# Two-layer dual-attention block followed by two-layer modulated two-stream block

A Trainium2 kernel in Tile, and a series of changes to it. Each change is traced through the code, then its result is given.

The kernel records its work as `Unit` objects in four streams: `sx` and `sh` for the two token streams, `sat` for attention, and `smod` for the modulation products. `plan` walks each stream in list order, picks the head unit with the smallest `(start, s.prio)`, and the last loop calls the unit functions in that order under `tc.manual_schedule()`. Projection and FFN weights arrive in three `raw` slots, are split by ScalarE and VectorE into high and low `F32R` parts in five `hl` slots, and are multiplied by TensorE as three matmuls per product into PSUM. Large working tiles share tags such as `A0`, `B1`, `y1`, `wt` and `p`, so one slot serves different stages in turn. Unit dependences constrain the emission order, and Tile supplies the semaphores and hands out the slots.

## The inputs

The reference program's inputs, by name, type and shape:

~~~text
x: float32 [1, 256, 1024]
norm1_g: float32 [2, 1024]
w_in: float32 [2, 1024, 3584]
ret_norm_g: float32 [2, 512]
sb_norm_g: float32 [2, 512]
w_out: float32 [2, 1024, 1024]
norm2_g: float32 [2, 1024]
w_gate: float32 [2, 1024, 2816]
w_up: float32 [2, 1024, 2816]
w_down: float32 [2, 2816, 1024]
final_g: float32 [1024]
c_2: float32 [1, 1024]
ctx_2: float32 [1, 256, 1024]
c_ctx_2: float32 [1024]
w_mod_2: float32 [2, 1024, 9216]
b_mod_2: float32 [2, 9216]
norm_pre_2: float32 [2, 3, 1024]
norm_post_2: float32 [2, 3, 1024]
ffn_w_gate_2: float32 [2, 2, 1024, 2816]
ffn_w_up_2: float32 [2, 2, 1024, 2816]
ffn_w_down_2: float32 [2, 2, 2816, 1024]
w_in_2: float32 [2, 1024, 2560]
w_out_2: float32 [2, 1024, 1024]
gmlp_v_gain_2: float32 [2, 4, 64]
gmlp_w_s_2: float32 [2, 4, 128, 128]
gmlp_b_s_2: float32 [2, 4, 128]
diff_lambda_2: float32 [2, 4, 64]
diff_subln_2: float32 [2, 128]
swa_sink_2: float32 [2, 4]
~~~

## The kernel

This version passes the check below. Parts that the changes do not touch are left out, as marked.

~~~python
import math
from contextlib import ExitStack
import numpy as np
import concourse.bass as bass
import concourse.tile as tile
from concourse import mybir
from concourse._compat import with_exitstack
F32 = mybir.dt.float32
F32R = mybir.dt.float32r
I32 = mybir.dt.int32
AF = mybir.ActivationFunctionType
ALU = mybir.AluOpType
AX = mybir.AxisListType
PSUM = bass.MemoryType.PSUM
P = 128
D = 1024
S = 256
KT = D // P
DEPTH = 2
DFF = 2816
NJ = DFF // P
EPS = 1e-6
NMOD = 9
IN1 = 3584
GC = 256
GW = 1024
R_SLOTS = 5
RAW_SLOTS = 3
LOOK = 12000.0
DIST = 2
MM = 112.0
MM5 = 215.0
XMODE = "ps"
MM4 = 432.0
C_ID = 0
C_ONE = 128
N_BASE = 256
C_COS1 = 0
C_SIN1 = 256
N_ROPE1 = 512
C_TRI = 0
C_VALID = 128
C_NEG = 256
C_ONED = 384
N_SB1 = 512
C_COS2 = 0
C_SIN2 = 256
C_ROT2 = 512
C_BAND = 640
N_C2 = 1152
N_DEC = 4 * 384
TABLES = (("base", N_BASE), ("rope1", N_ROPE1), ("sb1", N_SB1), ("c2", N_C2), ("dec", N_DEC))
def const_tables():
# ... lines 54 to 70 left out
    col = np.tile(np.arange(64, dtype=f), S // 64)
# ... lines 72 to 75 left out
    c2[:, C_COS2:C_COS2 + S] = np.tile(np.cos(ang2), (2, 1))
    c2[:, C_SIN2:C_SIN2 + S] = np.tile(np.sin(ang2), (2, 1))
# ... lines 78 to 92 left out
    return {"tab_" + n: a for n, a in t.items()}
class Gran:
    def __init__(self, ap, kind):
        self.ap, self.kind = ap, kind
        self.left = 0
        self.idx = None
        self.start = None
        self.hl = None
class Unit:
    def __init__(self, pe, fn, grans, deps, stream):
        self.pe, self.fn, self.grans, self.deps, self.stream = pe, fn, grans, deps, stream
        self.start = self.end = None
class Stream(list):
    __hash__ = object.__hash__
    def __init__(self, name, prio):
        super().__init__()
        self.name, self.prio = name, prio
    def add(self, pe, fn, grans=(), deps=()):
        u = Unit(pe, fn, tuple(grans), tuple(deps), self)
        for g in u.grans:
            g.left += 1
        self.append(u)
        return u
def plan(streams, r_slots):
    pos = {s: 0 for s in streams}
    t = 0.0
    order, grans = [], []
    left = {}
    avail = 4000.0
    gready = []
    gfree = []
    while any(pos[s] < len(s) for s in streams):
        best = None
        for s in streams:
# ... lines 127 to 131 left out
            for d, lat in u.deps:
# ... lines 133 to 135 left out
                start = max(start, d.end + lat)
            if not ok:
                continue
            n_new = 0
            rdy = avail
            for g in u.grans:
# ... lines 142 to 151 left out
                else:
                    start = max(start, gready[g.idx])
            if not ok:
                continue
            key = (start, s.prio)
            if best is None or key < best[0]:
                best = (key, s, u, start)
        assert best is not None, [(s.name, pos[s], len(s)) for s in streams]
        _, s, u, start = best
        pos[s] += 1
# ... lines 162 to 168 left out
                gready.append(avail)
                gfree.append(None)
                g.start = start
                left[g.idx] = g.left
                grans.append(g)
            left[g.idx] -= 1
        u.start = start
        u.end = start + u.pe
        for g in u.grans:
            if left[g.idx] == 0:
                gfree[g.idx] = u.end
        t = u.end
        order.append(u)
    return order, grans
@with_exitstack
def tile_two_blocks(ctx: ExitStack, tc, io, out):
    nc = tc.nc
    V, A, PE, G = nc.vector, nc.scalar, nc.tensor, nc.gpsimd
    ctx.enter_context(tc.manual_schedule())
    cpool = ctx.enter_context(tc.tile_pool(name="cpool", bufs=1))
    raw_p = ctx.enter_context(tc.tile_pool(name="raw_p", bufs=RAW_SLOTS))
    hl_p = ctx.enter_context(tc.tile_pool(name="hl_p", bufs=R_SLOTS))
    wk = ctx.enter_context(tc.tile_pool(name="wk", bufs=1))
    sm = ctx.enter_context(tc.tile_pool(name="sm", bufs=4))
    ps_mm = ctx.enter_context(tc.tile_pool(name="ps_mm", bufs=8, space=PSUM))
    cst = cpool.tile([P, N_BASE], F32, name="cst")
    ident = cst[:, C_ID:C_ID + 128]
    onec = cst[:, C_ONE:C_ONE + 128]
    dr = ctx.enter_context(tc.tile_pool(name="dr", bufs=1, space=bass.MemoryType.DRAM))
    res = [wk.tile([P, 2, D], F32, name=f"res{c}") for c in range(2)]
    X, H = 0, 1
    vecs = cpool.tile([P, 320], F32, name="vecs")
    V_N1, V_N2, V_FIN, V_RET, V_SB, V_SUB = 0, 16, 32, 40, 48, 56
    V_C, V_PRE, V_POST, V_BM = 58, 74, 122, 170
    sc = cpool.tile([P, 2, KT], F32, name="sc")
    modt = [cpool.tile([P, 72, 2], F32, name=f"modt{l}") for l in range(DEPTH)]
    gain = [[cpool.tile([P, 3, KT], F32, name=f"gain{l}{c}") for c in range(2)] for l in range(DEPTH)]
    coefd = [dr.tile([48, P], F32, name=f"coefd{l}") for l in range(DEPTH)]
    lamt = cpool.tile([P, DEPTH], F32, name="lamt")
    sinkt = cpool.tile([P, DEPTH, 4], F32, name="sinkt")
    subg = cpool.tile([P, DEPTH], F32, name="subg")
# ... lines 210 to 214 left out
    def t2k(shape, name):
        return wk.tile(shape, F32, tag="t2k", name=name, bufs=4)
    def t1k(shape, name):
        return wk.tile(shape, F32, tag="t1k", name=name, bufs=4)
    def at_ps(shape, name):
        return ps_mm.tile(shape, F32, tag="mm", name=name)
    def mm_ps(shape, name):
        return ps_mm.tile(shape, F32, tag="mm", name=name)
    def st_ps(name):
        return ps_mm.tile([P, 512], F32, tag="mm", name=name)
    WIDTH = {"m": P, "k": GC, "row": 512}
    def wsl(g, part, k, c0, n):
        w = WIDTH[g.kind]
        return g.hl[:, part, k * w + c0:k * w + c0 + n]
    def mm3(ps, lh, ll, rh, rl, first, last):
        PE.matmul(ps, lh, rh, start=first, stop=False)
        PE.matmul(ps, lh, rl, start=False, stop=False)
        PE.matmul(ps, ll, rh, start=False, stop=last)
    def proj(ps, g, y):
        for k in range(KT):
            mm3(ps, wsl(g, 0, k, 0, P), wsl(g, 1, k, 0, P), y[:, 0, k, :], y[:, 1, k, :],
                k == 0, k == KT - 1)
    def proj_t(ps, gp, y):
        for b in range(2):
            for k in range(KT):
                g = gp[k // 4]
                mm3(ps[:, b, :], y[:, 0, k, b * P:(b + 1) * P], y[:, 1, k, b * P:(b + 1) * P],
                    wsl(g, 0, k % 4, 0, GC), wsl(g, 1, k % 4, 0, GC), k == 0, k == KT - 1)
    def rsqrt_small(v):
        n = v.shape[1]
        y = sm.tile([P, 16], F32, tag="rs_y", name="rs_y")[:, :n]
        a = sm.tile([P, 16], F32, tag="rs_a", name="rs_a")[:, :n]
        vh = sm.tile([P, 16], F32, tag="rs_h", name="rs_h")[:, :n]
# ... lines 248 to 261 left out
    def rstd_from(ps, n, inv):
        v = sm.tile([P, 16], F32, tag="rs_v", name="rs_v")[:, :n]
        V.tensor_scalar(v, ps, inv, EPS, op0=ALU.mult, op1=ALU.add)
        return rsqrt_small(v)
    def bcast(rb, y):
        for j in range(y.shape[1]):
            PE.matmul(rb[:, j * P:(j + 1) * P], y[:, j:j + 1].to_broadcast([P, P]), ident,
                      start=True, stop=True)
    def sq_piece(c, b, e, src):
        if b == 0 and e == 0:
            ssq[c] = sm.tile([P, 2, 2], F32, tag=f"ssq{c}", name="ssq", bufs=2)
        A.activation(t2k([P, 512], "sq"), src, AF.Square, accum_out=ssq[c][:, b, e:e + 1])
    def rpiece(c, b, e):
        return res[c][:, b, e * 512:(e + 1) * 512]
    def rstd_tok(c):
        v = sm.tile([P, 16], F32, tag="rs_v", name="rs_v")[:, :2]
        V.tensor_add(v, ssq[c][:, :, 0], ssq[c][:, :, 1])
        V.tensor_scalar(v, v, 1.0 / D, EPS, op0=ALU.mult, op1=ALU.add)
        return rsqrt_small(v)
    def pre_units(st, c, gain_of, shift_of, deps):
        box = {}
        def head():
            r = rstd_tok(c)
            z = wk.tile([P, 2, D], F32, tag=f"A{c}", name=f"z{c}")
# ... lines 286 to 290 left out
        def tr(i):
            def fn():
                if i == 0:
                    ytile[c] = wk.tile([P, 2, KT, S], F32R, tag=f"y{c}", name=f"y{c}")
                y, z = ytile[c], box["z"]
                ps = mm_ps([P, 2, S], "mm_y")
                for j in range(2):
                    k = 2 * i + j
                    for b in range(2):
                        PE.transpose(ps[:, j, b * P:(b + 1) * P], z[:, b, k * P:(k + 1) * P], ident)
                for j in range(2):
                    k = 2 * i + j
                    if shift_of is None:
                        A.activation(y[:, 0, k, :], ps[:, j, :], AF.Copy, scale=gain_of(k))
                        V.scalar_tensor_tensor(y[:, 1, k, :], ps[:, j, :], gain_of(k), y[:, 0, k, :],
                                               op0=ALU.mult, op1=ALU.subtract)
                    else:
                        A.activation(y[:, 0, k, :], ps[:, j, :], AF.Identity, bias=shift_of(k), scale=gain_of(k))
                        t = t1k([P, S], "t")
                        V.scalar_tensor_tensor(t, ps[:, j, :], gain_of(k), y[:, 0, k, :],
                                               op0=ALU.mult, op1=ALU.subtract)
                        V.tensor_scalar_add(y[:, 1, k, :], t, shift_of(k))
# ... lines 313 to 319 left out
        def fn():
            r = rstd_tok(c)
            for b in range(2):
                for e in range(2):
                    t = t2k([P, 512], "t2")
                    V.scalar_tensor_tensor(t, fo[c][b][e], r[:, b:b + 1], ctab[c][:, e * 512:(e + 1) * 512],
                                           op0=ALU.mult, op1=ALU.mult)
                    V.tensor_add(rpiece(c, b, e), rpiece(c, b, e), t)
                    sq_piece(c, b, e, rpiece(c, b, e))
        return st.add(0, fn, deps=deps)
    def coef_unit(st, l, c, j):
        def fn():
            ctab[c] = wk.tile([P, D], F32, tag=f"coef{c}", name=f"coef{c}")
            r = (c * 3 + j) * 8
            G.dma_start(ctab[c], coefd[l][r:r + 8, :].rearrange("k p -> (k p)").unsqueeze(0).to_broadcast([P, D]))
        st.add(0, fn, deps=[(mod_done[l], 3000.0)])
    def row_units(st, c, gp, src_of, first, last, mode, deps):
        u = None
        order = ((0, 0), (0, 1), (1, 0), (1, 1)) if last else ((0, 0), (1, 0), (0, 1), (1, 1))
        for n_, (b, e) in enumerate(order):
            def fn(b=b, e=e, n_=n_):
                if first and n_ == 0:
                    if mode == "sb":
                        t = wk.tile([P, 2, D], F32, tag=f"A{c}", name=f"fo{c}")
                        fo[c] = [[t[:, x, y * 512:(y + 1) * 512] for y in range(2)] for x in range(2)]
                    else:
                        fo[c] = [[None, None], [None, None]]
                if mode == "sb":
                    ps = mm_ps([P, 512], "mm_r")
                else:
                    if first:
                        fo[c][b][e] = mm_ps([P, 512], "mm_f")
                    ps = fo[c][b][e]
                op, cl = (True, True) if mode == "sb" else (first, last)
                for k in range(2):
                    xh, xl = (t[:, b * P:(b + 1) * P] for t in src_of(k))
                    mm3(ps, xh, xl, wsl(gp[e], 0, k, 0, 512), wsl(gp[e], 1, k, 0, 512),
                        op and k == 0, cl and k == 1)
                if mode == "sb":
                    if first:
                        A.copy(fo[c][b][e], ps)
                    else:
                        V.tensor_add(fo[c][b][e], fo[c][b][e], ps)
                elif mode == "res" and last:
                    V.tensor_add(rpiece(c, b, e), rpiece(c, b, e), ps)
                if last:
                    sq_piece(c, b, e, rpiece(c, b, e) if mode == "res" else fo[c][b][e])
            u = st.add(6 * MM5, fn, grans=[gp[e]], deps=deps if n_ == 0 else ())
        return u
    def ffn(st, c, gg, gu, gd, mode, dep, pace):
        abox = {}
        cols = {}
        def col(j):
            def fn():
                y = ytile[c]
                ps = mm_ps([P, 2, S], "mm_c")
                proj(ps[:, 0, :], gg[j], y)
                proj(ps[:, 1, :], gu[j], y)
                sg = t1k([P, S], "sg")
                A.activation(sg, ps[:, 0, :], AF.Silu)
                a = t1k([P, S], "a")
                V.tensor_mul(a, sg, ps[:, 1, :])
                if j == 0:
                    abox["t"] = wk.tile([P, 4, 2, S], F32R, tag=f"B{c}", name=f"a{c}")
                hl = abox["t"][:, j % 4]
                A.copy(hl[:, 0, :], a)
                V.tensor_sub(hl[:, 1, :], a, hl[:, 0, :])
                abox[j] = hl
            cols[j] = st.add(48 * MM, fn, grans=[gg[j], gu[j]], deps=[dep] if j == 0 else ())
            pace.append(cols[j])
        def row(s):
            def src(k):
                t = abox[2 * s + k]
                return t[:, 0, :], t[:, 1, :]
            return row_units(st, c, gd[s], src, s == 0, s == NJ // 2 - 1, mode,
                             [(cols[2 * s + 1], 2200.0)])
        for j in range(NJ):
            col(j)
            if j >= 2 and j % 2 == 0:
                row(j // 2 - 1)
        return row(NJ // 2 - 1)
    def load_m(ap, n):
        return [Gran(ap[:, i * P:(i + 1) * P].rearrange("(k p) n -> p k n", p=P), "m") for i in range(n)]
    def load_k(ap, n):
        return [[Gran(ap[512 * e:512 * (e + 1), i * GC:(i + 1) * GC].rearrange("(k p) n -> p k n", p=P), "k")
                 for e in range(2)] for i in range(n)]
    def load_rows(ap, n):
        return [[Gran(ap[i * GC:(i + 1) * GC, 512 * e:512 * (e + 1)].rearrange("(k p) n -> p k n", p=P), "row")
                 for e in range(2)] for i in range(n)]
    def load_mix(ap, n, kcols):
        return [load_k(ap[:, i * GC:(i + 1) * GC], 1)[0] if i in kcols else load_m(ap[:, i * GC:(i + 1) * GC], 2)
                for i in range(n)]
    sx = Stream("x", 2)
    sh = Stream("h", 0)
    sat = Stream("att", 1)
    smod = Stream("mod", -1)
    tok = {}
    T1 = {}
    pace0, pace1 = [], []
    def start0():
        nc.sync.dma_start(cst, io["tab_base"])
        for b in range(2):
            nc.sync.dma_start(res[X][:, b, :], io["x"][0, b * P:(b + 1) * P, :])
        for n, tag in (("rope1", "kc"), ("sb1", "vc"), ("dec", "B1")):
            T1[n] = wk.tile([P, dict(TABLES)[n]], F32, tag=tag, name="tab_" + n)
            G.dma_start(T1[n], io["tab_" + n])
        rows = t2k([P, 4, P], "rows")
        r0, r1, r2, r3 = (rows[:, i, :] for i in range(4))
        def ld(r, at, src, n):
            G.dma_start(r[at:at + n, :], src)
# ... lines 430 to 459 left out
    def start2():
# ... lines 461 to 464 left out
        sl = sm.tile([P, DEPTH, 2], F32, tag="sl", name="sl", bufs=1)
        V.tensor_reduce(sl, pr, axis=AX.X, op=ALU.add)
        el = sm.tile([P, DEPTH, 2], F32, tag="el", name="el", bufs=1)
        A.activation(el, sl, AF.Exp)
        for l in range(DEPTH):
            li = 0.8 - 0.6 * math.exp(-0.3 * l)
            V.scalar_tensor_tensor(lamt[:, l:l + 1], el[:, l, 0:1], li, el[:, l, 1:2],
                                   op0=ALU.add, op1=ALU.subtract)
            V.tensor_scalar_mul(subg[:, l:l + 1], vecs[:, V_SUB + l:V_SUB + l + 1], 1.0 - li)
    sx.add(0, start0)
    u_s1 = sx.add(4 * MM, start1)
    u_s2 = sx.add(0, start2)
    totals = {}
    mod_done = [Unit(0, None, (), (), smod) for _ in range(DEPTH)]
    def mod_units(l, after, pace, starts):
        wm = io["w_mod_2"][l]
        M = {"raw": {}}
        def load(g):
            i, k = divmod(g, 8)
            if l == 0:
                if g == 0:
                    M["big"] = wk.tile([P, 4, D], F32, tag="y1", name="modbuf")
                r = M["big"][:, g % 2, :]
            else:
                r = wk.tile([P, D], F32, tag="wt", name="modraw", bufs=2)
            M["raw"][g] = r
            G.dma_start(r, wm[k * P:(k + 1) * P, i * D:(i + 1) * D])
        def part(g):
            i, k = divmod(g, 8)
            def fn():
                if g in starts:
                    load(g)
                    load(g + 1)
                if k == 0:
                    M["acc"] = ([M["big"][:, 2 + c, :] for c in range(2)] if l == 0 else
                                [wk.tile([P, D], F32, tag="p", name="modacc", bufs=3) for c in range(2)])
                r = M["raw"].pop(g)
                for c in range(2):
                    if k == 0:
                        V.tensor_scalar_mul(M["acc"][c], r, sc[:, c, k:k + 1])
                    else:
                        V.scalar_tensor_tensor(M["acc"][c], r, sc[:, c, k:k + 1], M["acc"][c],
                                               op0=ALU.mult, op1=ALU.add)
                if g + 2 < 72 and g + 2 not in starts and g + 1 not in starts:
                    load(g + 2)
            return fn
        def total(i):
            def fn():
                ps = st_ps("st_m")
                for c in range(2):
                    for j in range(8):
                        PE.matmul(ps[:, c * 8 + j:c * 8 + j + 1], M["acc"][c][:, j * P:(j + 1) * P], onec[:, 0:1],
                                  start=True, stop=True)
                bm = vecs[:, V_BM + 72 * l + 8 * i:V_BM + 72 * l + 8 * i + 8]
                V.tensor_add(modt[l][:, 8 * i:8 * i + 8, :].rearrange("p k c -> p c k"),
                             ps[:, :16].rearrange("p (c k) -> p c k", c=2), bm.unsqueeze(1).to_broadcast([P, 2, 8]))
            return fn
        def fin():
            cf = sm.tile([P, 2, 3, KT], F32, tag="cf", name="cf", bufs=1)
# ... lines 524 to 537 left out
        for g in range(72):
            u = smod.add(0, part(g), deps=[(pace[g * len(pace) // 72], 0.0)] + after)
            if g % 8 == 7:
                totals[l, g // 8] = smod.add(8 * MM4, total(g // 8), deps=[(u, 2500.0)])
        d = mod_done[l]
        d.fn = fin
        d.pe = 2 * MM
        smod.append(d)
    def mgain(l, c, j):
        return lambda k: gain[l][c][:, j, k:k + 1]
    def mshift(l, c, j):
        return lambda k: modt[l][:, 24 * j + k, c:c + 1]
    def split_o(c, k, n, src):
        o = otile[c]
        A.copy(o[:, 0, k:k + n, :], src)
        V.tensor_sub(o[:, 1, k:k + n, :], src, o[:, 0, k:k + n, :])
    def block1_layer(l, dep):
        gw = load_mix(io["w_in"][l], IN1 // GC, (4, 5, 12, 13))
        B = {}
        def alloc1():
            kq = wk.tile([P, 2, 4, S], F32, tag="k2", name="kq")
            vg = wk.tile([P, 2, 4 * S], F32, tag="v2", name="vg1")
            skq = wk.tile([P, 2, 4, S], F32, tag="A0", name="skq")
            svo = wk.tile([P, 2, 4 * S], F32, tag="A1", name="svo")
# ... lines 562 to 565 left out
            B["ro"] = B["so"] = svo[:, 1].rearrange("p (h n) -> p h n", h=4)
        u = pre_units(sx, X, lambda k: vecs[:, V_N1 + 8 * l + k:V_N1 + 8 * l + k + 1], None, dep)
        first = [(u, 2500.0)]
        ev = {}
        def rope(name, gi):
            def fn():
                ps = mm_ps([P, 2, S], "mm_c")
                for m in range(2):
                    proj(ps[:, m, :], gw[gi][m], ytile[X])
                hb = gi % 2
                if gi == 2:
                    alloc1()
                dst = B[name][:, 2 * hb:2 * hb + 2, :]
                t2 = t2k([P, 2, S], "rt")
                cos = T1["rope1"][:, C_COS1:C_COS1 + S].unsqueeze(1).to_broadcast([P, 2, S])
                V.tensor_mul(dst, ps, cos)
                for a, b in ((0, 64), (64, 0)):
                    sn = T1["rope1"][b:b + 64, C_SIN1:C_SIN1 + S].unsqueeze(1).to_broadcast([64, 2, S])
                    V.tensor_mul(t2[a:a + 64], ps[b:b + 64], sn)
                V.tensor_add(dst, dst, t2)
            return fn
        def plain(name, gi, scale):
            def fn():
                ps = mm_ps([P, 2, S], "mm_c")
                for m in range(2):
                    proj(ps[:, m, :], gw[gi][m], ytile[X])
                hb = gi % 2
                dst = B[name][:, 2 * hb:2 * hb + 2, :]
                if name == "rg":
                    A.activation(dst, ps, AF.Silu)
                elif scale != 1.0:
                    A.mul(dst, ps, scale)
                else:
                    A.copy(dst, ps)
            return fn
        def tokm(name, gi):
            def fn():
                ps = mm_ps([P, 2, GC], "mm_c")
                proj_t(ps, gw[gi], ytile[X])
                hb = gi % 2
                A.copy(B[name][:, :, hb * GC:(hb + 1) * GC], ps)
            return fn
        order = [(rope("rk", 2), 2, "rk0"), (rope("rq", 0), 0, "rq0"), (tokm("rv", 4), 4, "rv0"),
                 (rope("rk", 3), 3, "rk1"), (rope("rq", 1), 1, "rq1"), (tokm("rv", 5), 5, "rv1"),
                 (plain("sk", 10, 1.0), 10, "sk0"), (plain("sq", 8, 128 ** -0.5), 8, "sq0"),
                 (tokm("sv", 12), 12, "sv0"), (plain("sk", 11, 1.0), 11, "sk1"),
                 (plain("sq", 9, 128 ** -0.5), 9, "sq1"), (tokm("sv", 13), 13, "sv1"),
                 (plain("rg", 6, 1.0), 6, "rg0"), (plain("rg", 7, 1.0), 7, "rg1")]
        for fn, gi, nm in order:
            ev[nm] = sx.add(48 * MM, fn, grans=gw[gi], deps=first)
            pace0.append(ev[nm])
            first = ()
        def av(ps, v, h, w):
            PE.matmul(ps[:, :S], v[:, 0, h * P:(h + 1) * P], w[:, 0:S], start=True, stop=False)
            PE.matmul(ps[:, P:S], v[:, 1, h * P:(h + 1) * P], w[:, S:S + P], start=False, stop=True)
        def scores(ps, k, q, h):
            PE.matmul(ps[:, 0:S], k[:, h, 0:P], q[:, h, :], start=True, stop=True)
            PE.matmul(ps[:, S:S + P], k[:, h, P:S], q[:, h, P:S], start=True, stop=True)
        ret = []
        for h in range(4):
# ... lines 626 to 632 left out
            def r2(h=h):
                if h == 0:
                    B["rq2"] = wk.tile([P, 4, S], F32, tag="wt", name="rq2", bufs=2)
                ps = at_ps([P, 512], "at_o")
                av(ps, B["rv"], h, B["rw", h])
                A.copy(B["ro"][:, h, :], ps[:, :S])
            u2 = sat.add(1.5 * MM4, r2, deps=[(u1, 1200.0), (ev[f"rv{h // 2}"], 1000.0)])
            def r3(h=h):
                ps = at_ps([P, 512], "at_m")
                PE.matmul(ps[:, :S], T1["sb1"][:, C_ONED:C_ONED + P], B["ro"][:, h, :], start=True, stop=True)
                V.tensor_sub(B["ro"][:, h, :], B["ro"][:, h, :], ps[:, :S])
                A.activation(B["rq2"][:, h, :], B["ro"][:, h, :], AF.Square)
# ... lines 645 to 655 left out
        for h in range(4):
            def s1(h=h):
                ps = at_ps([P, 512], "at_z")
                scores(ps, B["sk"], B["sq"], h)
                if h % 2 == 0:
                    B["zz"] = wk.tile([P, 2, 384], F32, tag="p", name="z", bufs=3)
# ... lines 662 to 684 left out
            def s3(h=h):
                if h == 0:
                    B["sq2"] = wk.tile([P, 4, S], F32, tag="wt", name="sq2", bufs=2)
# ... lines 688 to 692 left out
        def rapply():
            otile[X] = wk.tile([P, 2, KT, S], F32R, tag="y0", name="o0")
# ... lines 695 to 724 left out
        for i in range(4):
            dep = [(ura, 2500.0)] if i == 0 else ([(usa, 2500.0)] if i == 2 else ())
            def src(k, i=i):
                o = otile[X]
                return o[:, 0, 2 * i + k, :], o[:, 1, 2 * i + k, :]
            u = row_units(sx, X, go[i], src, i == 0, i == 3, "res", dep)
        u = pre_units(sx, X, lambda k: vecs[:, V_N2 + 8 * l + k:V_N2 + 8 * l + k + 1], None, [(u, 1000.0)])
        if l == DEPTH - 1:
            def fg():
                ctab[X] = wk.tile([P, D], F32, tag="coef0", name="fing")
                G.dma_start(ctab[X], io["final_g"].unsqueeze(0).to_broadcast([P, D]))
            sx.add(0, fg)
        u = ffn(sx, X, load_m(io["w_gate"][l], NJ), load_m(io["w_up"][l], NJ),
                load_rows(io["w_down"][l], 11), "res", (u, 1500.0), pace0)
        return [(u, 1000.0)], usa
    dep = [(u_s1, 0.0)]
    for l in range(DEPTH):
        dep, usa1 = block1_layer(l, dep)
    def fin_norm():
        r = rstd_tok(X)
        for b in range(2):
            for e in range(2):
                V.scalar_tensor_tensor(rpiece(X, b, e), rpiece(X, b, e), r[:, b:b + 1],
                                       ctab[X][:, e * 512:(e + 1) * 512], op0=ALU.mult, op1=ALU.mult)
                sq_piece(X, b, e, rpiece(X, b, e))
    u_fin = sx.add(0, fin_norm, deps=dep)
    mod_units(0, [(u_s2, 0.0)], pace0[:62], (0,))
    K2 = {}
    att_first, att_end = {}, {}
    C2 = {}
    def open2():
        for b in range(2):
            for e in range(2):
                sq_piece(H, b, e, rpiece(H, b, e))
        C2["t"] = wk.tile([P, N_C2], F32, tag="c2", name="tab_c2")
        G.dma_start(C2["t"], io["tab_c2"])
    u_open = sh.add(0, open2, deps=[(usa1, 0.0), (mod_done[0], 1000.0)])
    ORDER = [5, 6, 7, 8, 9, 2, 3, 4, 1, 0]
    def attn2(l, c, main, gw, kv_only, dep, kvdeps):
        B = {}
        nk = 4 if c == X else 2
        n = nk * P
        n0 = nk - 2
        half = slice(S, 2 * S) if c == X else slice(0, S)
        ev = {}
        late = []
        def flush():
            while late:
                late.pop(0)()
        def colps(gi):
            ps = mm_ps([P, 2, S], "mm_c")
            for m in range(2):
                proj(ps[:, m, :], gw[gi][m], ytile[c])
            return ps
        def rope2(dst, src, m):
# ... lines 780 to 787 left out
            V.tensor_add(dst, dst, t[:, :m, :])
        def step(name, fn, g, deps=(), after=None):
            u = main.add(48 * MM, fn, grans=g, deps=deps)
            ev[name] = u
            todo, late[:] = list(late), []
            for f in todo:
                f()
            if after is not None:
                late.append(lambda: ev.__setitem__(name, main.add(2 * MM4, after, deps=[(u, 1000.0)])))
        def alloc():
            at = wk.tile([P, KT, S], F32, tag=f"A{c}", name=f"at{c}")
            bt = wk.tile([P, KT, S], F32, tag=f"B{c}", name=f"bt{c}")
            B["q"], B["qc"], B["cos"] = at[:, 0:4], at[:, 4:6], at[:, 6:8]
            B["bo"], B["gv"], B["gu"] = bt[:, 0:4], bt[:, 4:6], bt[:, 6:8]
            if c == H:
                K2["k"] = wk.tile([P, 4, 512], F32, tag="k2", name="k2")
                K2["v"] = wk.tile([P, 4, 512], F32, tag="v2", name="v2")
                K2["kc"] = wk.tile([P, 512], F32, tag="kc", name="kc")
                K2["vc"] = wk.tile([P, 4, P], F32, tag="vc", name="vc")
        def roped(name, gi, dst_of, scale, nop, deps=()):
            box = {}
            def fn():
                if name == "kb0":
                    alloc()
                ps = colps(gi)
                t = dst_of() if c == H else t2k([P, 2, S], "kr")
                if scale == 1.0:
                    A.copy(t, ps)
                else:
                    A.mul(t, ps, scale)
                box["t"] = t
            def after():
                rope2(dst_of(), box["t"], 2)
            step(name, fn, gw[gi], deps, after if c == X else None)
        def vb(i):
            def fn():
                ps = mm_ps([P, 2, GC], "mm_c")
                proj_t(ps, gw[7 + i], ytile[c])
                A.copy(K2["v"][:, n0:n0 + 2, i * GC:(i + 1) * GC], ps)
            step(f"vb{i}", fn, gw[7 + i])
        def kcvc():
            box = {}
            def fn():
                ps = colps(9)
                t = t2k([P, 2, S], "kcr")
                A.copy(t, ps)
                box["t"] = t
            def after():
                t = box["t"]
                ps = at_ps([P, 512], "at_t")
                for b in range(2):
                    PE.transpose(ps[:, b * P:(b + 1) * P], t[:, 1, b * P:(b + 1) * P], ident)
                A.copy(K2["vc"][:, n0:n0 + 2, :].rearrange("p b n -> p (b n)"), ps[:, :S])
                if c == X:
                    rope2(K2["kc"][:, half].unsqueeze(1), t[:, 0:1, :], 1)
                else:
                    V.tensor_copy(K2["kc"][:, half], t[:, 0, :])
            step("kcvc", fn, gw[9], (), after)
        def uvv():
            def fn():
                ps = mm_ps([P, 2, GC], "mm_c")
                proj_t(ps, gw[1], ytile[c])
                vf = B["gv"]
                A.activation(vf, ps, AF.Gelu_apprx_tanh)
                v = vf.rearrange("p b n -> p (b n)").rearrange("p (a d) -> p a d", d=64)
                q = t2k([P, 8, 64], "t2")
                V.tensor_mul(q, v, v)
                ss = sm.tile([P, 8], F32, tag="gss", name="gss", bufs=2)
                V.tensor_reduce(ss, q, axis=AX.X, op=ALU.add)
                r = rstd_from(ss, 8, 1.0 / 64)
                V.tensor_mul(v, v, r.unsqueeze(2).to_broadcast([P, 8, 64]))
                V.tensor_mul(vf, vf, K2["vg"].unsqueeze(1).to_broadcast([P, 2, GC]))
            step("v", fn, gw[1])
        def uvu():
            def fn():
                A.activation(B["gu"], colps(0), AF.Gelu_apprx_tanh)
            step("u", fn, gw[0])
        roped("kb0", 5, lambda: K2["k"][:, 0:2, half], 1.0, 1, [dep])
        vb(0)
        roped("kb1", 6, lambda: K2["k"][:, 2:4, half], 1.0, 1)
# ... lines 868 to 872 left out
        if c == H or l == DEPTH - 1:
            def layer_consts():
                ws = t2k([P, 4, P], "wsr")
                nc.sync.dma_start(ws, io["gmlp_w_s_2"][l].rearrange("h p q -> p h q"))
                vb_ = wk.tile([P, 512], F32, tag="vgbs", name="vgbs")
# ... lines 878 to 885 left out
            def wst():
# ... lines 887 to 889 left out
                K2["ws"] = wk.tile([P, 4, P], F32, tag="ws", name="ws")
# ... lines 891 to 898 left out
        def ptile():
            return wk.tile([P, 2, 512], F32, tag="p", name="p", bufs=3)
        def soft(p, ps, extra=None):
            m = sm.tile([P, 1], F32, tag="m", name="m", bufs=8)
            V.tensor_reduce(m, ps[:, :n], axis=AX.X, op=ALU.max, negate=True)
            if extra is not None:
                V.scalar_tensor_tensor(m, extra, -1.0, m, op0=ALU.mult, op1=ALU.min)
            s = sm.tile([P, 1], F32, tag="s", name="s", bufs=8)
            A.activation(p[:, :n], ps[:, :n], AF.Exp, bias=m, accum_out=s)
            if extra is not None:
                e = sm.tile([P, 1], F32, tag="e", name="e", bufs=8)
# ... lines 910 to 912 left out
        def recip(se):
            s, e = se
            if e is not None:
                V.tensor_add(s, s, e)
            r = sm.tile([P, 1], F32, tag="r", name="r", bufs=8)
            V.reciprocal(r, s)
            return r
        def transpose_w(w, wt, b):
            ps = at_ps([P, 4, P], "at_t")
            for j in range(nk):
                PE.transpose(ps[:, j, :], w[:, j * P:(j + 1) * P], ident)
            A.copy(wt[:, :nk, b * P:(b + 1) * P], ps[:, :nk, :])
        items = []
        for h in range(4):
            for b in range(2):
# ... lines 928 to 941 left out
                def trp(h=h, b=b):
                    if b == 0:
                        B["wt", h] = wk.tile([P, 4, S], F32, tag="wt", name="wt", bufs=2)
                    transpose_w(B["w"].pop(0), B["wt", h], b)
                def avf(h=h):
                    ps = at_ps([P, 512], "at_o")
                    for j in range(nk):
                        PE.matmul(ps[:, :S], K2["v"][:, j, h * P:(h + 1) * P], B["wt", h][:, j, :],
                                  start=(j == 0), stop=(j == nk - 1))
                    A.copy(B["bo"][:, h, :], ps[:, :S])
                    B["bq"] = t1k([P, S], "bq")
                    A.activation(B["bq"], ps[:, :S], AF.Square)
                def bst(h=h):
                    if h == 0:
                        B["brv"] = sm.tile([P, 8], F32, tag=f"brv{c}", name="brv", bufs=1)
# ... lines 957 to 963 left out
        for v in range(2):
            for g in range(2):
                for b in range(2):
# ... lines 967 to 974 left out
                    def tr(hh=hh, b=b):
                        p, se = B["pc", hh, b]
                        V.tensor_scalar_mul(p[:, :n], p[:, :n], recip(se))
                        B["w"] = B["w"] + [p]
                    def trp(hh=hh, b=b):
                        if b == 0:
                            B["wtc", hh] = wk.tile([P, 4, S], F32, tag="wt", name="wtc", bufs=2)
                        transpose_w(B["w"].pop(0), B["wtc", hh], b)
# ... lines 983 to 993 left out
        def add_sc(i):
            scu.append(sat.add(items[i][0], items[i][1], deps=items[i][2] + extra))
# ... lines 996 to 1000 left out
        for i in range(len(items)):
# ... lines 1002 to 1008 left out
            if items[i][4]:
                av, ad, bst = items[i][4]
                def go_av(av=av, ad=ad, bst=bst, tu=tu):
                    u = sat.add(nk * MM4, av, deps=[(tu, 1200.0)] + ad)
                    if bst is not None:
                        post.append(lambda: sat.add(MM4, bst, deps=[(u, 1000.0)]))
                    return u
# ... lines 1016 to 1020 left out
        def gm():
# ... lines 1022 to 1031 left out
            otile[c] = wk.tile([P, 2, KT, S], F32R, tag=f"y{c}", name=f"o{c}")
            split_o(c, 0, 2, tf)
            split_o(c, 6, 2, B["cos"])
            B["brs"] = rsqrt_small(B["brv"])
        ug = sat.add(8 * MM4 / 2, gm, deps=[(ev["v"], 5000.0), (ev["u"], 1500.0), (last, 800.0)])
        def bapply():
            for hb in range(2):
                rb = st_ps("st_rb")
                bcast(rb, B["brs"][:, 4 * hb:4 * hb + 4])
                V.scalar_tensor_tensor(B["bo"][:, 2 * hb:2 * hb + 2, :], B["bo"][:, 2 * hb:2 * hb + 2, :],
                                       subg[:, l:l + 1], rb.rearrange("p (j n) -> p j n", j=2),
                                       op0=ALU.mult, op1=ALU.mult)
                split_o(c, 2 + 2 * hb, 2, B["bo"][:, 2 * hb:2 * hb + 2, :])
        uba = sat.add(8 * MM4 / 2, bapply, deps=[(ug, 3500.0)])
        return {0: (ug, 2500.0), 3: (ug, 3500.0), 1: (uba, 2500.0), 2: (uba, 2500.0)}, ev
    cur = {X: [(u_fin, 4500.0)], H: [(u_open, 3000.0)] + [(u, 0.0) for u, _ in dep]}
    hpace = [[], []]
    for l in range(DEPTH):
        last = l == DEPTH - 1
        f0 = (load_m(io["ffn_w_gate_2"][l, 0], NJ), load_m(io["ffn_w_up_2"][l, 0], NJ),
              load_rows(io["ffn_w_down_2"][l, 0], 11))
        gw = load_mix(io["w_in_2"][l], 10, (1, 7, 8))
        qcw = io["w_in_2"][l][:, 4 * GC:5 * GC].rearrange("(k p) (v g d) -> p k v g d", p=P, v=2, g=2)
        gw[4] = [Gran([qcw[:, :, v, g, :] for v in range(2)], "m") for g in range(2)]
        go = load_rows(io["w_out_2"][l], 4)
        f1 = (load_m(io["ffn_w_gate_2"][l, 1], NJ), load_m(io["ffn_w_up_2"][l, 1], NJ),
              load_rows(io["ffn_w_down_2"][l, 1], 11))
        hev = None
        for c, main in ((H, sh), (X, sx)):
            mode = "sb" if c == H else XMODE
            junk = []
            u = pre_units(main, c, mgain(l, c, 0), mshift(l, c, 0), cur[c] + [(mod_done[l], 1500.0)])
            coef_unit(main, l, c, 0)
            u = ffn(main, c, *f0, mode, (u, 1500.0), hpace[0] if c == H and l == 0 else junk)
            u = post_units(main, c, [(u, 1000.0)])
            u = pre_units(main, c, mgain(l, c, 1), mshift(l, c, 1), [(u, 5500.0)])
            kvdeps = [] if c == H else [(hev[k], 1500.0) for k in ("kb0", "kb1", "kcvc", "vb1")]
            if not (last and c == H):
                coef_unit(main, l, c, 1)
            od, ev = attn2(l, c, main, gw, last and c == H, (u, 1500.0), kvdeps)
            if c == H:
                hev = ev
# ... lines 1074 to 1076 left out
                def src(k, i=i, c=c):
                    o = otile[c]
                    return o[:, 0, 2 * i + k, :], o[:, 1, 2 * i + k, :]
                u = row_units(main, c, go[i], src, n_ == 0, n_ == 3, mode, [od[i]])
            att_end[l, c] = od[1][0]
            u = post_units(main, c, [(u, 1000.0)])
            u = pre_units(main, c, mgain(l, c, 2), mshift(l, c, 2), [(u, 5500.0)])
            coef_unit(main, l, c, 2)
            u = ffn(main, c, *f1, "ps" if last else mode, (u, 1500.0), hpace[1] if c == H and l == 0 else junk)
            u = post_units(main, c, [(u, 1000.0)])
            cur[c] = [(u, 5500.0)]
        if l == 0:
            n0 = 32
            mod_units(1, [(mod_done[0], 0.0)], [hpace[0][g * 21 // n0] for g in range(n0)]
                      + [hpace[1][g * 21 // (72 - n0)] for g in range(72 - n0)], (0, n0))
            for u in smod:
                if any(d in hpace[1] for d, _ in u.deps):
                    u.deps += ((att_end[0, X], 0.0),)
            att_first[0, H].deps += ((totals[1, n0 // 8 - 1], 0.0),)
    def finish():
        for b in range(2):
            nc.sync.dma_start(out[0, b * P:(b + 1) * P, :], res[X][:, b, :])
    sx.add(0, finish, deps=cur[X])
    order, grans = plan([sx, sat, sh, smod], R_SLOTS)
    st = {"dma": 0, "piece": 0}
    raws = {}
    NP = 2
    PW = GW // NP
    def emit_dma():
        while st["dma"] < len(grans) and st["dma"] - RAW_SLOTS < st["piece"] // NP:
            g = grans[st["dma"]]
            r = raw_p.tile([P, GW], F32, tag="raw", name="raw")
# ... lines 1109 to 1116 left out
    def emit_piece():
        i, p = divmod(st["piece"], NP)
        g = grans[i]
        if p == 0:
            g.hl = hl_p.tile([P, 2, GW], F32R, tag="hl", name="hl")
        r = raws[i]
        c = slice(p * PW, (p + 1) * PW)
        A.copy(g.hl[:, 0, c], r[:, c])
        V.tensor_sub(g.hl[:, 1, c], r[:, c], g.hl[:, 0, c])
        st["piece"] += 1
        if p == NP - 1:
            raws.pop(i)
            emit_dma()
    used = {g.idx: g.left for g in grans}
    first = True
    for u in order:
        need = max([g.idx for g in u.grans], default=-1)
        while not first and st["piece"] < NP * len(grans):
            i, p = divmod(st["piece"], NP)
            if i >= R_SLOTS and used[i - R_SLOTS] > 0:
                assert i > need
                break
            if i > need and u.start < grans[i].start - LOOK + p * 700.0:
                break
            emit_piece()
        u.fn()
        for g in u.grans:
            used[g.idx] -= 1
        if first:
            first = False
            emit_dma()
_INS = ["x", "norm1_g", "w_in", "ret_norm_g", "sb_norm_g", "w_out", "norm2_g", "w_gate", "w_up", "w_down", "final_g",
        "c_2", "ctx_2", "c_ctx_2", "w_mod_2", "b_mod_2", "norm_pre_2", "norm_post_2", "ffn_w_gate_2", "ffn_w_up_2",
        "ffn_w_down_2", "w_in_2", "w_out_2", "gmlp_v_gain_2", "gmlp_w_s_2", "gmlp_b_s_2", "diff_lambda_2",
        "diff_subln_2", "swa_sink_2"]
def kernel(**inputs):
    import numpy as _np
    import concourse.bacc as _bacc
    import concourse.tile as _tile
    from concourse import mybir as _mybir
# ... lines 1157 to 1160 left out
    for name in _INS + list(tabs):
        a = tabs[name] if name in tabs else _np.ascontiguousarray(inputs[name])
        arrays[f"in_{name}_dram"] = a
        io[name] = nc.dram_tensor(f"in_{name}_dram", a.shape, _mybir.dt.from_np(a.dtype), kind="ExternalInput").ap()
    out = nc.dram_tensor("out_0_dram", (1, S, D), F32, kind="ExternalOutput").ap()
# ... lines 1166 to 1170 left out
~~~

## The check

Each version is built for the chip and then run in the instruction-level simulator with its race detector on. The run must end, and the outputs must be finite and agree with the reference within bounds. A version can fail by a data race (a PSUM bank conflict among them), a semaphore race, a deadlock, NaN or inf, wrong values, a read of memory that it has not written, or a refusal by the build. The simulator fills memory that was never written with NaN and refuses most reads of bytes that still belong to an earlier tile. Tile gives a tile its slot at its first write; tiles of one tag take their slots in the order in which the code first writes them, while other ready work may be reordered; a deadlock over slots is found when the kernel is built.

## Change 1, to the kernel above

~~~diff
--- before.py
+++ after.py
@@ -412,7 +412,7 @@
     sx = Stream("x", 2)
     sh = Stream("h", 0)
     sat = Stream("att", 1)
-    smod = Stream("mod", -1)
+    smod = Stream("mod", 5)
     tok = {}
     T1 = {}
     pace0, pace1 = [], []
@@ -1044,7 +1044,7 @@
                 split_o(c, 2 + 2 * hb, 2, B["bo"][:, 2 * hb:2 * hb + 2, :])
         uba = sat.add(8 * MM4 / 2, bapply, deps=[(ug, 3500.0)])
         return {0: (ug, 2500.0), 3: (ug, 3500.0), 1: (uba, 2500.0), 2: (uba, 2500.0)}, ev
-    cur = {X: [(u_fin, 4500.0)], H: [(u_open, 3000.0)] + [(u, 0.0) for u, _ in dep]}
+    cur = {X: [(u_fin, 4500.0)], H: [(u_open, 3000.0)]}
     hpace = [[], []]
     for l in range(DEPTH):
         last = l == DEPTH - 1
~~~

The change moves the `smod` stream's priority from -1 to 5 and drops the dependence of the `H` stream's first `pre_units` on the end of block 1. Two things are to be checked: whether every earlier reader of the slots tagged `A1`, `B1` and `y1` is emitted before `H` takes them, and whether the `modraw` and `modacc` tiles still alternate safely with attention's `wt` and `p` tiles.

`svo` holds tag `A1`, `T1["dec"]` holds `B1` and `modbuf` holds `y1` during block 1. `H` takes these tags in `pre_units` and `ffn`, behind `u_open`, which keeps `deps=[(usa1, 0.0), (mod_done[0], 1000.0)]`. `plan` walks each stream in list order, so `mod_done[0]` follows the 72 parts and nine totals that read `modbuf`. Part 71 waits for `pace0[61]`, since 71 × 62 // 72 is 61. At 36 entries per layer that is FFN column 11 of layer 1, behind the row products that waited for `ura` and `usa`. Block 1's attention is therefore emitted before `H` takes a tag.

Layer 1's parts 0 to 31 wait for `hpace[0]`, columns of `H`'s first FFN, and so follow block 1's attention. With `n0 = 32` in `starts`, parts 30 and 31 load nothing, so part 31 reads the last of the first 32 `modraw` tiles. `att_first[0, H]` waits for total 3, which reads the last `modacc` pair before part 32. Parts 32 to 71 wait for `att_end[0, X]`, and layer-1 `pre_units` waits for `mod_done[1]`. Priority 5 only breaks ties in `key = (start, s.prio)` and overrides none of these edges.

Verdict: it passes the check.

Result: the version passed the check.

## Change 2, to the kernel above

~~~diff
--- before.py
+++ after.py
@@ -30,7 +30,7 @@
 DIST = 2
 MM = 112.0
 MM5 = 215.0
-XMODE = "ps"
+XMODE = "sb"
 MM4 = 432.0
 C_ID = 0
 C_ONE = 128
~~~

The change sets `XMODE` to "sb", so most of the `X` stream's block-2 row products accumulate in an SBUF tile `fo0` instead of held PSUM banks. Two things are to be checked: whether each earlier tile tagged `A0` has had its last read emitted before `fo0` is first written, and whether `post_units` and `sq_piece` read `fo[X]` only after its last partial sum is added.

`XMODE` reaches `row_units` as `mode`, which is tested only inside the unit functions; `st.add(6 * MM5, fn, ...)` and its dependences do not use it, so the planned order stays. In an FFN, the `A0` tile before `fo0` is `z0`, whose last reads are the transposes in `tr`, earlier in `sx` than the first row unit. Before the `w_out` rows it is `at0`, last read by `split_o(c, 6, 2, B["cos"])` in `gm`. The first row unit waits for `ug` or for `uba`, which follows `ug`. `A0` has no reader left.

Each "sb" unit takes `op, cl = (True, True)`, so its six matmuls open and close a group in its own `mm_r` tile. That tile is 512 fp32, one bank by the Trainium skill's PSUM page. The first group is copied into `fo`, and later ones are added by VectorE.

When `last` is set, `sq_piece` follows that `V.tensor_add` in the same function. `post_units` waits for `u`, the last row unit added, so both read complete sums.

Verdict: it passes the check.

Result: the version passed the check.

## Change 3, on top of change 1

~~~diff
--- before.py
+++ after.py
@@ -1044,7 +1044,7 @@
                 split_o(c, 2 + 2 * hb, 2, B["bo"][:, 2 * hb:2 * hb + 2, :])
         uba = sat.add(8 * MM4 / 2, bapply, deps=[(ug, 3500.0)])
         return {0: (ug, 2500.0), 3: (ug, 3500.0), 1: (uba, 2500.0), 2: (uba, 2500.0)}, ev
-    cur = {X: [(u_fin, 4500.0)], H: [(u_open, 3000.0)]}
+    cur = {X: [(u_fin, 4500.0)], H: [(u_open, 3000.0)] + [(u, 0.0) for u, _ in dep]}
     hpace = [[], []]
     for l in range(DEPTH):
         last = l == DEPTH - 1
~~~

The change puts back the dependence of the `H` stream's first `pre_units` on the end of block 1, while `smod` keeps priority 5. Two things are to be checked: whether `plan` can still place every unit with `H` held back and `smod` last in ties, and whether the `modraw` and `modacc` tiles are released before attention needs their `wt` and `p` slots.

After the loop `dep` holds one unit, the last row product of layer 1's FFN in `sx`. Block 1's units received their dependences before any `sh` unit existed, and the later `deps +=` lines touch only `smod` and `att_first[0, H]`. Layer-0 parts wait on `pace0` and `u_s2`, so `mod_done[0]` is reached without `H`. The restored edge from `sx` to `sh` closes no circle. `smod` units carry no `grans`, so coming last in ties takes none of the five weight slots; it delays a part and drops no edge.

Layer-1 part 0 loads tiles 0 and 1, and parts 0 to 29 load tiles 2 to 31. Parts 30 and 31 load nothing, because 32 is in `starts`. Part 31 thus reads the last of these 32 `modraw` tiles, and total 3 reads the last `modacc` pair before part 32. `att_first[0, H]` waits for that total, so attention finds both `wt` slots and all three `p` slots free of modulation tiles. Parts 32 to 71 wait for `att_end[0, X]`, and block 2's layer-1 `pre_units` waits for `mod_done[1]`.

Verdict: it passes the check.

Result: the version passed the check.

## Change 4, on top of change 1

~~~diff
--- before.py
+++ after.py
@@ -30,7 +30,7 @@
 DIST = 2
 MM = 112.0
 MM5 = 215.0
-XMODE = "ps"
+XMODE = "sb"
 MM4 = 432.0
 C_ID = 0
 C_ONE = 128
@@ -476,10 +476,12 @@
     u_s2 = sx.add(0, start2)
     totals = {}
     mod_done = [Unit(0, None, (), (), smod) for _ in range(DEPTH)]
-    def mod_units(l, after, pace, starts):
+    def mod_units(l, after, pace):
         wm = io["w_mod_2"][l]
         M = {"raw": {}}
         def load(g):
+            if g >= 72:
+                return
             i, k = divmod(g, 8)
             if l == 0:
                 if g == 0:
@@ -492,9 +494,9 @@
         def part(g):
             i, k = divmod(g, 8)
             def fn():
-                if g in starts:
-                    load(g)
-                    load(g + 1)
+                if g == 0:
+                    load(0)
+                    load(1)
                 if k == 0:
                     M["acc"] = ([M["big"][:, 2 + c, :] for c in range(2)] if l == 0 else
                                 [wk.tile([P, D], F32, tag="p", name="modacc", bufs=3) for c in range(2)])
@@ -505,8 +507,7 @@
                     else:
                         V.scalar_tensor_tensor(M["acc"][c], r, sc[:, c, k:k + 1], M["acc"][c],
                                                op0=ALU.mult, op1=ALU.add)
-                if g + 2 < 72 and g + 2 not in starts and g + 1 not in starts:
-                    load(g + 2)
+                load(g + 2)
             return fn
         def total(i):
             def fn():
@@ -748,7 +749,7 @@
                                        ctab[X][:, e * 512:(e + 1) * 512], op0=ALU.mult, op1=ALU.mult)
                 sq_piece(X, b, e, rpiece(X, b, e))
     u_fin = sx.add(0, fin_norm, deps=dep)
-    mod_units(0, [(u_s2, 0.0)], pace0[:62], (0,))
+    mod_units(0, [(u_s2, 0.0)], pace0[:62])
     K2 = {}
     att_first, att_end = {}, {}
     C2 = {}
@@ -1088,7 +1089,7 @@
         if l == 0:
             n0 = 32
             mod_units(1, [(mod_done[0], 0.0)], [hpace[0][g * 21 // n0] for g in range(n0)]
-                      + [hpace[1][g * 21 // (72 - n0)] for g in range(72 - n0)], (0, n0))
+                      + [hpace[1][g * 21 // (72 - n0)] for g in range(72 - n0)])
             for u in smod:
                 if any(d in hpace[1] for d, _ in u.deps):
                     u.deps += ((att_end[0, X], 0.0),)
~~~

The change sets `XMODE` to "sb" and removes `starts` from `mod_units`, so every `part(g)` loads `g + 2` up to 71. Two things are to be checked: whether each earlier tile tagged `A0` is finished with before `fo0` is first written, and whether the `modraw` tiles loaded by parts 30 and 31 are released before layer-0 attention needs both `wt` slots.

Ahead of an FFN's `fo0`, `z0` is last read by transposes earlier in `sx`. Ahead of the `w_out` rows, `at0` is last read in `gm`, for which those rows wait. `A0` is in order.

The layer-1 pace list has 32 + 40 entries, so part `g` waits on entry `g`. Parts from 32 on wait on `hpace[1]` and therefore gain `att_end[0, X]`. Part 30 now calls `load(32)` and part 31 `load(33)`, which fill both `wt` slots. `att_first[0, H]` waits for total 3, which follows part 31, so these loads precede attention.

Then `transpose_w` must copy into `B["wt", h]`: two slots exist, two are held, none is free. Only the VectorE reads in parts 32 and 33 release them. Those parts are emitted after `uba` of `X`, which needs `bo`, which `avf` computes from `wt`. Part 32 also has `k == 0` and first writes `modacc` under tag `p`, behind attention's `p` tiles. Attention waits on the parts and the parts on attention: a deadlock.

Verdict: it deadlocks.

Result: the version deadlocked.

~~~text
DeadlockException: Deadlock detected!
Tile raw_13275 (needed by I-13276, InstDMACopy from kernel.py::1115) is waiting for a slot of tag 'raw' (without tag= or offset=, a tile's tag is its name) of pool 'raw_p' (bufs=3); all of that tag's slots are held by raw_12531, raw_12538, raw_12595.
Tile coef1_14321 (needed by I-14322, InstDMACopy from kernel.py::334) is waiting for a slot of tag 'coef1' (without tag= or offset=, a tile's tag is its name) of pool 'wk' (bufs=1); all of that tag's slots are held by coef1_11375.
Tile wt_12936 (needed by I-12940, InstTensorCopy from kernel.py::925) is waiting for a slot of tag 'wt' (without tag= or offset=, a tile's tag is its name) of pool 'wk' (bufs=2); all of that tag's slots are held by modraw_12866, modraw_12870.
[cut]
~~~
